# RG-LRU output projection: where the low halves of the last two y chunks are made, and the order in which TensorE consumes the y chunks

A Trainium2 kernel in raw Bass, reviewed for correctness before it was run.

## The reference

~~~python
import jax, jax.numpy as jnp
from jax import lax
import numpy as np
D_MODEL = 1024
BATCH = 1
SEQ = 128
DEPTH = 2
DEC_BATCH = 1
DEC_SEQ = 256
PAST_LEN = 128
GRID_W = 64
N_MIXERS = 2
EPS = 1e-6
N_MOD = 9
D_FF = 2816
FFN_RES = 0.5
D_RNN = 1280
RG_BLOCKS = 10
RG_BLOCK = D_RNN // RG_BLOCKS
CONV_W = 4
CONV_PAD_L = (CONV_W - 1) // 2
RG_C = 8.0
GLA_HEADS = 4
GLA_QK = D_MODEL // 2
GLA_V = D_MODEL
GLA_DK = GLA_QK // GLA_HEADS
GLA_DV = GLA_V // GLA_HEADS
GLA_RANK = 16
GLA_TAU = 16.0
GLA_CHUNK = 32
GLA_IN = 2 * GLA_QK + 2 * GLA_V + 2 * GLA_RANK
kernel_name = "hybrid_rglru_gla_diffusion_step"
def rms_norm(x, g):
    xf = x.astype(jnp.float32)
    y = xf * lax.rsqrt(jnp.mean(xf * xf, axis=-1, keepdims=True) + EPS)
    return (y * g.astype(jnp.float32)).astype(x.dtype)
def ada_mod(cvec, w, b):
    m = jax.nn.silu(cvec) @ w + b
    return m.reshape(-1, 1, N_MOD, D_MODEL)
def modulated(x, mod, gains, j):
    return rms_norm(x, gains[j]) * (1.0 + mod[:, :, 3 * j + 1]) + mod[:, :, 3 * j]
def swiglu(h, w_in, w_out):
    g, u = jnp.split(h @ w_in, 2, axis=-1)
    return (jax.nn.silu(g) * u) @ w_out
def half_ffn(x, mod, gains, j, w_in, w_out):
    return x + FFN_RES * mod[:, :, 3 * j + 2] * swiglu(modulated(x, mod, gains, j), w_in, w_out)
def centred_dwconv(x, w, b):
    y = lax.conv_general_dilated(x, w[:, None, :], window_strides=(1,),
                                 padding=[(CONV_PAD_L, CONV_W - 1 - CONV_PAD_L)],
                                 dimension_numbers=('NWC', 'WIO', 'NWC'),
                                 feature_group_count=x.shape[-1])
    return y + b
def rglru_scan(xc, w_a, b_a, w_i, b_i, lam, h0, reverse):
    bsz, t_len, _ = xc.shape
    f32 = jnp.float32
    xf = xc.astype(f32)
    xb = xf.reshape(bsz, t_len, RG_BLOCKS, RG_BLOCK)
    r = jax.nn.sigmoid(jnp.einsum('btnk,nkj->btnj', xb, w_a.astype(f32)).reshape(bsz, t_len, D_RNN) + b_a.astype(f32))
    gi = jax.nn.sigmoid(jnp.einsum('btnk,nkj->btnj', xb, w_i.astype(f32)).reshape(bsz, t_len, D_RNN) + b_i.astype(f32))
    log_a = -RG_C * r * jax.nn.softplus(-lam.astype(f32))
    a = jnp.exp(log_a)
    u = jnp.sqrt(-jnp.expm1(2.0 * log_a)) * (gi * xf)
    def step(h, inp):
        a_t, u_t = inp
        h = a_t * h + u_t
        return h, h
    h_last, hs = lax.scan(step, h0.astype(f32), (a.swapaxes(0, 1), u.swapaxes(0, 1)), reverse=reverse)
    return hs.swapaxes(0, 1), h_last
def rglru_mixer(h, w_in, conv_w, conv_b, w_a, b_a, w_i, b_i, lam, w_out, h0_f, h0_b):
    gate_br, x_br = jnp.split(h @ w_in, 2, axis=-1)
    xc = centred_dwconv(x_br, conv_w, conv_b)
    y_f, s_f = rglru_scan(xc, w_a[0], b_a[0], w_i[0], b_i[0], lam[0], h0_f, False)
    y_b, s_b = rglru_scan(xc, w_a[1], b_a[1], w_i[1], b_i[1], lam[1], h0_b, True)
    y = (y_f + y_b).astype(h.dtype) * jax.nn.gelu(gate_br)
    return y @ w_out, jnp.stack([s_f, s_b], axis=1)
def gla_chunked(q, k, v, log_g, s0):
    bsz, t_len, n_h = q.shape[0], q.shape[1], q.shape[2]
    n_chunks = t_len // GLA_CHUNK
    def chunk(a):
        return a.reshape((bsz, n_chunks, GLA_CHUNK) + a.shape[2:])
    q, k, v, log_g = chunk(q), chunk(k), chunk(v), chunk(log_g)
    b = jnp.cumsum(log_g, axis=2)
    b_last = b[:, :, -1:]
    causal = jnp.tril(jnp.ones((GLA_CHUNK, GLA_CHUNK), dtype=bool))[None, None, :, :, None, None]
    rel = jnp.where(causal, b[:, :, :, None] - b[:, :, None, :], -jnp.inf)
    scores = jnp.einsum('bnihd,bnjhd,bnijhd->bnhij', q, k, jnp.exp(rel))
    o_intra = jnp.einsum('bnhij,bnjhv->bnihv', scores, v)
    u = jnp.einsum('bnchk,bnchv->bnhkv', k * jnp.exp(b_last - b), v)
    a_chunk = jnp.exp(b_last[:, :, 0])
    def step(s, inp):
        a_n, u_n = inp
        return a_n[..., None] * s + u_n, s
    s_final, s_enter = lax.scan(step, s0, (jnp.moveaxis(a_chunk, 1, 0), jnp.moveaxis(u, 1, 0)))
    s_enter = jnp.moveaxis(s_enter, 0, 1)
    o_inter = jnp.einsum('bnchk,bnhkv->bnchv', q * jnp.exp(b), s_enter)
    return (o_intra + o_inter).reshape(bsz, t_len, n_h, v.shape[-1]), s_final
def gla_mixer(h, w_in, w_g2, b_g, g_norm, w_out, s0_f, s0_b):
    bsz, t_len, _ = h.shape
    f32 = jnp.float32
    proj = h @ w_in
    q, k, v, r, z_f, z_b = jnp.split(proj, [GLA_QK, 2 * GLA_QK, 2 * GLA_QK + GLA_V,
                                          2 * GLA_QK + 2 * GLA_V, 2 * GLA_QK + 2 * GLA_V + GLA_RANK], axis=-1)
    q = q.astype(f32).reshape(bsz, t_len, GLA_HEADS, GLA_DK) * (GLA_DK ** -0.5)
    k = k.astype(f32).reshape(bsz, t_len, GLA_HEADS, GLA_DK)
    v = v.astype(f32).reshape(bsz, t_len, GLA_HEADS, GLA_DV)
    def log_gate(z, w2, bias):
        zz = z.astype(f32) @ w2.astype(f32) + bias.astype(f32)
        return (-jax.nn.softplus(-zz) / GLA_TAU).reshape(bsz, t_len, GLA_HEADS, GLA_DK)
    def flip(t):
        return jnp.flip(t, axis=1)
    o_f, s_f = gla_chunked(q, k, v, log_gate(z_f, w_g2[0], b_g[0]), s0_f.astype(f32))
    o_b, s_b = gla_chunked(flip(q), flip(k), flip(v), flip(log_gate(z_b, w_g2[1], b_g[1])), s0_b.astype(f32))
    o = o_f + flip(o_b)
    o = o * lax.rsqrt(jnp.mean(o * o, axis=-1, keepdims=True) + EPS) * g_norm.astype(f32).reshape(GLA_HEADS, GLA_DV)
    o = o.reshape(bsz, t_len, GLA_V).astype(h.dtype) * jax.nn.silu(r)
    return o @ w_out, jnp.stack([s_f, s_b], axis=1)
def to_col_major(x, rows):
    bsz, t_len, d = x.shape
    return x.reshape(bsz, rows, GRID_W, d).swapaxes(1, 2).reshape(bsz, t_len, d)
def from_col_major(x, rows):
    bsz, t_len, d = x.shape
    return x.reshape(bsz, GRID_W, rows, d).swapaxes(1, 2).reshape(bsz, t_len, d)
def setup_inputs(seed: int = 0) -> dict:
    key = jax.random.key(seed)
    ks = iter(jax.random.split(key, 32))
    n_a = (DEPTH + 1) // 2
    n_b = DEPTH // 2
    f32 = jnp.float32
    def nrm(shape, scale):
        return jax.random.normal(next(ks), shape, f32) * scale
    x_prompt = nrm((BATCH, SEQ, D_MODEL), 1.0)
    x_sample = nrm((DEC_BATCH, DEC_SEQ, D_MODEL), 1.0)
    c = nrm((DEC_BATCH, D_MODEL), 1.0)
    state_rglru = nrm((DEC_BATCH, n_a, 2, D_RNN), 1.0)
    state_gla = nrm((DEC_BATCH, n_b, 2, GLA_HEADS, GLA_DK, GLA_DV), 1.0)
    c_ctx = nrm((D_MODEL,), 1.0)
    ada_w = nrm((DEPTH, D_MODEL, N_MOD * D_MODEL), 0.5 * D_MODEL ** -0.5)
    ada_b = nrm((DEPTH, N_MOD * D_MODEL), 0.02)
    norm_g = 1.0 + nrm((DEPTH, 3, D_MODEL), 0.05)
    ffn_w_in = nrm((DEPTH, 2, D_MODEL, 2 * D_FF), D_MODEL ** -0.5)
    ffn_w_out = nrm((DEPTH, 2, D_FF, D_MODEL), D_FF ** -0.5)
    rg_w_in = nrm((n_a, D_MODEL, 2 * D_RNN), D_MODEL ** -0.5)
    rg_conv_w = nrm((n_a, CONV_W, D_RNN), CONV_W ** -0.5)
    rg_conv_b = nrm((n_a, D_RNN), 0.02)
    rg_w_a = nrm((n_a, 2, RG_BLOCKS, RG_BLOCK, RG_BLOCK), RG_BLOCK ** -0.5)
    rg_b_a = nrm((n_a, 2, D_RNN), 0.02)
    rg_w_i = nrm((n_a, 2, RG_BLOCKS, RG_BLOCK, RG_BLOCK), RG_BLOCK ** -0.5)
    rg_b_i = nrm((n_a, 2, D_RNN), 0.02)
    a_init = jax.random.uniform(next(ks), (n_a, 2, D_RNN), f32, minval=0.9, maxval=0.999) ** (1.0 / RG_C)
    rg_lambda = jnp.log(a_init) - jnp.log1p(-a_init)
    rg_w_out = nrm((n_a, D_RNN, D_MODEL), D_RNN ** -0.5)
    gla_w_in = nrm((n_b, D_MODEL, GLA_IN), D_MODEL ** -0.5)
    gla_w_g2 = nrm((n_b, 2, GLA_RANK, GLA_QK), GLA_RANK ** -0.5)
    gla_b_g = nrm((n_b, 2, GLA_QK), 0.02)
    gla_norm = 1.0 + nrm((n_b, GLA_V), 0.05)
    gla_w_out = nrm((n_b, GLA_V, D_MODEL), GLA_V ** -0.5)
    final_norm = 1.0 + nrm((D_MODEL,), 0.05)
    return {"x_prompt": x_prompt, "x_sample": x_sample, "c": c, "state_rglru": state_rglru,
            "state_gla": state_gla, "c_ctx": c_ctx, "ada_w": ada_w, "ada_b": ada_b, "norm_g": norm_g,
            "ffn_w_in": ffn_w_in, "ffn_w_out": ffn_w_out, "rg_w_in": rg_w_in, "rg_conv_w": rg_conv_w,
            "rg_conv_b": rg_conv_b, "rg_w_a": rg_w_a, "rg_b_a": rg_b_a, "rg_w_i": rg_w_i, "rg_b_i": rg_b_i,
            "rg_lambda": rg_lambda, "rg_w_out": rg_w_out, "gla_w_in": gla_w_in, "gla_w_g2": gla_w_g2,
            "gla_b_g": gla_b_g, "gla_norm": gla_norm, "gla_w_out": gla_w_out, "final_norm": final_norm}
def reference(x_prompt, x_sample, c, state_rglru, state_gla, c_ctx, ada_w, ada_b, norm_g, ffn_w_in, ffn_w_out,
              rg_w_in, rg_conv_w, rg_conv_b, rg_w_a, rg_b_a, rg_w_i, rg_b_i, rg_lambda, rg_w_out,
              gla_w_in, gla_w_g2, gla_b_g, gla_norm, gla_w_out, final_norm):
    rows = x_sample.shape[1] // GRID_W
    n_prompt = x_prompt.shape[0]
    rg_states, gla_states = [], []
    xp, xs = x_prompt, x_sample
    for i in range(DEPTH):
        mod_p = ada_mod(c_ctx, ada_w[i], ada_b[i])
        mod_s = ada_mod(c, ada_w[i], ada_b[i])
        xp = half_ffn(xp, mod_p, norm_g[i], 0, ffn_w_in[i, 0], ffn_w_out[i, 0])
        xs = half_ffn(xs, mod_s, norm_g[i], 0, ffn_w_in[i, 0], ffn_w_out[i, 0])
        hp = modulated(xp, mod_p, norm_g[i], 1)
        hs = modulated(xs, mod_s, norm_g[i], 1)
        j = i // N_MIXERS
        if i % N_MIXERS == 0:
            rg = (rg_w_in[j], rg_conv_w[j], rg_conv_b[j], rg_w_a[j], rg_b_a[j], rg_w_i[j], rg_b_i[j],
                  rg_lambda[j], rg_w_out[j])
            zero = jnp.zeros((n_prompt, D_RNN), jnp.float32)
            yp, st = rglru_mixer(hp, *rg, zero, zero)
            ys, _ = rglru_mixer(hs, *rg, state_rglru[:, j, 0], state_rglru[:, j, 1])
            rg_states.append(st.astype(x_prompt.dtype))
        else:
            gl = (gla_w_in[j], gla_w_g2[j], gla_b_g[j], gla_norm[j], gla_w_out[j])
            zero = jnp.zeros((n_prompt, GLA_HEADS, GLA_DK, GLA_DV), jnp.float32)
            yp, st = gla_mixer(hp, *gl, zero, zero)
            ys_cm, _ = gla_mixer(to_col_major(hs, rows), *gl, state_gla[:, j, 0], state_gla[:, j, 1])
            ys = from_col_major(ys_cm, rows)
            gla_states.append(st.astype(x_prompt.dtype))
        xp = xp + mod_p[:, :, 5] * yp
        xs = xs + mod_s[:, :, 5] * ys
        xp = half_ffn(xp, mod_p, norm_g[i], 2, ffn_w_in[i, 1], ffn_w_out[i, 1])
        xs = half_ffn(xs, mod_s, norm_g[i], 2, ffn_w_in[i, 1], ffn_w_out[i, 1])
    y_prompt = rms_norm(xp, final_norm)
    y_sample = rms_norm(xs, final_norm)
    new_state_rglru = jnp.stack(rg_states, axis=1)
    new_state_gla = jnp.stack(gla_states, axis=1)
    return (y_prompt, y_sample, new_state_rglru, new_state_gla)
_drawn_inputs = setup_inputs
def setup_inputs(seed=0):
    import zlib
    import numpy as np
    out = dict(_drawn_inputs(seed))
    spreads = {}
    factors = {'state_gla': 6.757, 'rg_b_a': 8.0, 'rg_b_i': 7.551, 'gla_b_g': 5.195, 'gla_norm': 6.323}
    for name, (base, spread) in spreads.items():
        noise = np.random.default_rng([zlib.crc32(name.encode()), seed]).standard_normal(out[name].shape)
        drawn = base * np.exp(spread * noise) if base else spread * noise
        out[name] = __import__('jax').numpy.asarray(drawn.astype(out[name].dtype))
    for name, factor in factors.items():
        out[name] = (out[name] * factor).astype(out[name].dtype)
    return out
~~~

## The kernel before

This version passed the check below.

Parts that the change does not touch are left out, as marked.

~~~python
from contextlib import ExitStack
import numpy as np
import concourse.bass as bass
from concourse import mybir
F32 = mybir.dt.float32
F32R = mybir.dt.float32r
U8 = mybir.dt.uint8
ACT = mybir.ActivationFunctionType
ALU = mybir.AluOpType
P = 128
D = 1024
DC = D // P
TP, TS = 128, 256
T = TP + TS
GROUPS = [(0, TP, 0), (TP, TS, 1)]
GRID_W = 64
ROWS = TS // GRID_W
EPS = 1e-6
N_MOD = 9
DF = 2816
FC = DF // P
DR = 1280
RC = DR // P
CW = 4
HEADS = 4
DV = 256
RANK = 16
TAU = 16.0
QSCALE = float(P) ** -0.5
NT = T // P
LEVELS = [64, 32, 16, 8, 4, 2, 1]
NLEV = len(LEVELS)
RG_SEQ = [("x", 0), ("x", 1), ("x", 2), ("x", 3), ("x", 4), ("g", 0), ("x", 5), ("b", 0), ("g", 2), ("x", 6),
          ("b", 1), ("g", 3), ("x", 7), ("b", 2), ("g", 4), ("b", 3), ("x", 8), ("b", 4), ("g", 5), ("x", 9),
          ("g", 6), ("b", 5), ("b", 6), ("b", 7), ("g", 7), ("b", 8), ("b", 9), ("g", 8)]
RG_AT = {item: n for n, item in enumerate(RG_SEQ)}
GATE_PAIRS = (0, 8)
GATES_BEFORE = [0, 4, 7, 10, 13, 16, 19, 22, 25, 29]
X_BANK = [0, 1, 2, 3, 0, 1, 0, 1, 0, 1]
X_AFTER_CONV = {4: 1, 5: 2, 6: 5, 7: 6, 8: 7, 9: 8}
B_BANK = [2, 3, 2, 3, 2, 3, 0, 2, 3, 1]
B_AFTER_CONV = {0: 3, 1: 4, 6: 9, 9: 10}
B_AFTER_GELU = {2: 1, 3: 2, 4: 3, 5: 4, 7: 5, 8: 6}
# ... lines 44 to 47 left out
RING = 4
KH = FC // 2
WMAX = KH * P
PHASES = [("ffn_in0", 2 * FC, DC * P), ("ffn_out0", 2 * DC, WMAX), ("rg", len(RG_SEQ), DC * P),
# ... lines 52 to 56 left out
BASE, WIDTH, COUNT = {}, [], {}
# ... lines 58 to 61 left out
BLOCKS = len(WIDTH)
ADA_PER_LAYER = N_MOD * DC
ADA_START = 2 * DC
ADA_TURNS = (FC - 2) // 4
ADA_TURN = [6, 4, 4]
ADA_LAST = [2, 4, 4]
ADA_IN = [ADA_TURNS * ADA_TURN[f] + ADA_LAST[f] for f in range(3)]
ADA_OUT = 2 * DC
ADA_OUT_AT = [0, 0, 1, 1, 1, 2, 1, 1, 1, 2, 1, 1, 1, 1, 1, 1]
assert sum(ADA_OUT_AT) == ADA_OUT
assert ADA_START + sum(ADA_IN) + 3 * ADA_OUT == 2 * ADA_PER_LAYER
ADA_BY_DVE = (3, 5)
ADA_BY_PE = (0, 1, 2, 4, 6, 7)
ADA_PE = 2 * len(ADA_BY_PE)
ADA_RING = 2
SMALL = {}
# ... lines 78 to 83 left out
SMALL_W = _at
def build(nc, d):
    ctx = ExitStack()
    def sb(name, shape, dt=F32, scope=None):
        return (scope or ctx).enter_context(nc.sbuf_tensor(name, shape, dt))
    def sem(name):
        return ctx.enter_context(nc.semaphore(name))
    with ctx:
# ... lines 92 to 173 left out
        WZ = (DC - 1) * 2 * RANK + P
        wz_hi = sb("wz_hi", [P, WZ], F32R, ctx)
        wz_lo = sb("wz_lo", [P, WZ], F32R, ctx)
        bank = [ctx.enter_context(nc.psum_tensor(f"bank{i}", [P, 512], F32)) for i in range(4)]
        wide = ctx.enter_context(nc.psum_tensor("wide", [P, 1024], F32))
        bank += [wide[:, 0:512], wide[:, 512:1024]]
        bank += [ctx.enter_context(nc.psum_tensor(f"bank{i}", [P, 512], F32)) for i in (6, 7)]
# ... lines 181 to 211 left out
        w_hi = sem("w_hi")
        w_split = sem("w_split")
        w_used = sem("w_used")
        drained = sem("drained")
        ada_loaded = [sem(f"ada_loaded{s}") for s in range(ADA_RING)]
# ... lines 217 to 231 left out
        dve_seq = sem("dve_seq")
        act_seq = sem("act_seq")
        sq_made = sem("sq_made")
        sq_added = sem("sq_added")
        sum_done = sem("sum_done")
        std_ready = sem("std_ready")
        sq_ready = sem("sq_ready")
        factor_ready = sem("factor_ready")
        rinv_ready = sem("rinv_ready")
        y_ready = sem("y_ready")
        hhi_ready = sem("hhi_ready")
        h_ready = sem("h_ready")
        silu_ready = sem("silu_ready")
        ahi_ready = sem("ahi_ready")
        a_ready = sem("a_ready")
        tap_ready = sem("tap_ready")
        conv_step = sem("conv_step")
        conv_done = sem("conv_done")
        xchi_ready = sem("xchi_ready")
        xc_ready = sem("xc_ready")
        gate_done = sem("gate_done")
        tanh_a = sem("tanh_a")
        tanh_i = sem("tanh_i")
        gate_read = sem("gate_read")
        rg_root = sem("rg_root")
        rg_p = sem("rg_p")
        rg_q = sem("rg_q")
        rg_u = sem("rg_u")
        rg_first = sem("rg_first")
        rg_cut = sem("rg_cut")
        rg_scanned = sem("rg_scanned")
        rg_kept = sem("rg_kept")
        rg_sum = sem("rg_sum")
        rg_yc = sem("rg_yc")
        rg_yhi = sem("rg_yhi")
        rg_yready = sem("rg_yready")
        rgc_ready = sem("rgc_ready")
        gelu_ready = sem("gelu_ready")
        z_done = sem("z_done")
        z_copied = sem("z_copied")
        zz_done = sem("zz_done")
        sp_ready = sem("sp_ready")
        zz_drained = sem("zz_drained")
        b_ready = sem("b_ready")
        v_copied = sem("v_copied")
        d_ready = sem("d_ready")
        e_ready = sem("e_ready")
        qkt_ready = sem("qkt_ready")
        s_done = sem("s_done")
        s_drained = sem("s_drained")
        bl_ready = sem("bl_ready")
        ei_ready = sem("ei_ready")
        kbar_ready = sem("kbar_ready")
        qe_ready = sem("qe_ready")
        q_ready = sem("q_ready")
        ofactor = sem("ofactor")
        obc = sem("obc")
        kt_done = sem("kt_done")
        kt_copied = sem("kt_copied")
        u_done = sem("u_done")
        u_copied = sem("u_copied")
        st_ready = sem("st_ready")
        o_done = sem("o_done")
        o_copied = sem("o_copied")
        r_copied = sem("r_copied")
        state_out = sem("state_out")
        r_tanh = sem("r_tanh")
        v_taken = sem("v_taken")
        half_g = sem("half_g")
        osum_done = sem("osum_done")
        ostd = sem("ostd")
        osg = sem("osg")
        og = sem("og")
# ... lines 305 to 319 left out
        LATE = 4
        STAGE_BEFORE = [None, "ffn_out0", "rg_out", "ffn_out1", "ffn_out2", "gla_out", "ffn_out3"]
# ... lines 322 to 331 left out
        ZZ_AT = [(0, 1, 2, 3), (4, 5), (6, 7), ()]
        zz_tmp = [tmp_a[:, 0, 0:T], tmp_a[:, 1, 0:T], ss[:, :], sq[:, :]]
        V_BANKS = [0, 1, 2, 3, 6, 7]
# ... lines 335 to 339 left out
        TURN_AT, STATE_AT, OUT_AT, SUM_AT = [8, 10, 11, 13], [9, 11, 12, 14], [9, 11, 12, 14], [10, 12, 14]
        GAIN_AT = [10, 12, 14]
        GLA_OUT_BANK = [0, 2, 3, 1]
# ... lines 343 to 350 left out
        def _(sp):
# ... lines 352 to 355 left out
            def phase(name, src):
                base = BASE[name]
                start = 0 if base else 1
                with sp.Fori(start, COUNT[name] // RING) as i:
                    for b in range(RING):
                        sp.wait_ge(w_split, RING * i + (base + b - RING + 1))
                        load_block(src, i, b)
            sp.dma_start(small[:, :], d["small"]).then_inc(small_loaded, 16)
# ... lines 364 to 379 left out
            for n, (kind, m) in enumerate(RG_SEQ):
                s, g = n % RING, len(gates_of(m))
                sp.wait_ge(w_split, BASE["rg"] + n - RING + 1)
                if kind == "g":
                    sp.dma_start(raw[:, s, 0:g * 4 * P].rearrange("p (a k) -> p a k", a=g),
# ... lines 385 to 404 left out
        def _(pool):
# ... lines 406 to 408 left out
            pool.memset(reset[:, :], 1.0).then_inc(consts, 1)
            pool.wait_ge(consts, 3)
            pool.memset(reset[:, :].rearrange("p (n t) -> p n t", t=P)[:, :, 0:1], 0.0).then_inc(consts, 1)
            def ada_run(first, n):
                with pool.Fori(0, n // ADA_RING) as i:
                    for b in range(ADA_RING):
                        pool.wait_ge(ada_used, ADA_RING * i + (first + b - ADA_RING + 1))
                        pool.wait_ge(consts, 1)
                        pool.dma_start(ada_raw[:, b, :],
                                       d["ada_w"][bass.ds(ADA_RING * i + (first + b), 1)].rearrange("a p k -> p (a k)")
                                       ).then_inc(ada_loaded[b], 16)
            def ada_load(n):
                pool.wait_ge(ada_used, n - ADA_RING + 1)
                pool.dma_start(ada_raw[:, n % ADA_RING, :], d["ada_w"][n]).then_inc(ada_loaded[n % ADA_RING], 16)
            def low_y(m):
                pool.wait_ge(rg_yhi, m + 1)
                nc.gpsimd.tensor_tensor(y_lo[:, m, :], y32[:, m, :], y_hi[:, m, :].bitcast(F32),
                                        ALU.subtract).then_inc(rg_yready, 1)
            n_ada = ADA_START
            for f in (0, 1, 2):
                ada_run(n_ada, ADA_IN[f])
                n_ada += ADA_IN[f]
                if f == 0:
                    pool.wait_ge(w_used, BASE["ffn_out0"])
                    pool.dma_start(mask_in, d["masks"]).then_inc(masks_loaded, 16)
                for n in range(n_ada, n_ada + ADA_OUT):
                    ada_load(n)
                n_ada += ADA_OUT
                if f == 0:
                    for m in range(RC):
                        pool.wait_ge(rg_scanned, 2 * m + 2)
                        s = s_slot[m % len(s_slot)]
                        nc.gpsimd.tensor_copy(rg_state[:, 0, m:m + 1], s[:, 0, TP - 1:TP])
                        nc.gpsimd.tensor_copy(rg_state[:, 1, m:m + 1], s[:, 1, 0:1]).then_inc(rg_kept, 1)
                        if m >= 2:
                            low_y(m - 2)
                    for m in (RC - 2, RC - 1):
                        low_y(m)
            for hd in range(HEADS):
                pool.wait_ge(b_ready, 2 * hd + 2)
                for l, s in enumerate(LEVELS):
                    n = hd * NLEV + l
                    if n >= 4:
                        pn = n - 4
                        pool.wait_ge(s_done, pn // NLEV * (NLEV + 1) + pn % NLEV + 2)
                    f, b = (bcum[:, hd, j, :].rearrange("p (n h s) -> p n h s", h=2, s=s) for j in range(2))
                    eq, ek = (e_slot[n % 4][:, j, :].rearrange("p (n h s) -> p n h s", h=2, s=s) for j in range(2))
                    nb = T // (2 * s)
                    ref_f = f[:, :, 0, s - 1:s].to_broadcast([P, nb, s])
                    ref_b = b[:, :, 1, 0:1].to_broadcast([P, nb, s])
                    nc.gpsimd.tensor_tensor(eq[:, :, 1, :], f[:, :, 1, :], ref_f, ALU.subtract)
                    nc.gpsimd.tensor_tensor(eq[:, :, 0, :], b[:, :, 0, :], ref_b, ALU.subtract)
                    nc.gpsimd.tensor_tensor(ek[:, :, 0, :], ref_f, f[:, :, 0, :], ALU.subtract)
                    nc.gpsimd.tensor_tensor(ek[:, :, 1, :], ref_b, b[:, :, 1, :], ALU.subtract).then_inc(d_ready, 1)
        @block.tensor
        def _(pe):
            def tile(out, slot, ks, hi, lo, start, stop, at=0):
                for j, k in enumerate(ks):
                    w = slice((at + j) * P, (at + j + 1) * P)
                    pe.matmul(out, w_hi_sb[:, slot, w], hi[k], start=start and j == 0, stop=False)
                    pe.matmul(out, w_hi_sb[:, slot, w], lo[k], start=False, stop=False)
                    last = pe.matmul(out, w_lo_sb[:, slot, w], hi[k], start=False,
                                     stop=stop and j == len(ks) - 1)
                return last
            h_chunks = ([h_hi[:, k, :] for k in range(DC)], [h_lo[:, k, :] for k in range(DC)])
            a_chunks = ([a_hi[:, k, :] for k in range(FC)], [a_lo[:, k, :] for k in range(FC)])
            y_chunks = ([y_hi[:, k, :] for k in range(RC)], [y_lo[:, k, :] for k in range(RC)])
            def keep_busy(n):
                for _ in range(n):
                    pe.matmul(bank[7][:, 0:P], ones[:, :], ident, start=True, stop=True)
            def first_sums(q):
                pe.wait_ge(sq_added, (DC - 2) * (q + 1))
                for t in range(NT):
                    pe.matmul(sum_ps[:, t:t + 1], ss[:, t * P:(t + 1) * P], ones[:, 0:1], start=t == 0, stop=False)
            def norm_sums(q):
                if q:
                    first_sums(q)
                    keep_busy(4)
                if q == 0:
                    pe.wait_ge(sq_ready, 1)
                    for t in range(NT):
                        pe.matmul(sum_ps[:, t:t + 1], ss[:, t * P:(t + 1) * P], ones[:, 0:1], start=t == 0, stop=False)
                else:
                    pe.wait_ge(sq_sample, q)
                for t in (1, 2, 0):
                    if t == 0:
                        pe.wait_ge(sq_ready, q + 1)
                    last = pe.matmul(sum_ps[:, t:t + 1], sq_last[:, t * P:(t + 1) * P], ones[:, 0:1], start=False,
                                     stop=t == 0)
                last.then_inc(sum_done, 1)
            def spread_factor(q):
                pe.wait_ge(factor_ready, q + 1)
                for t in range(NT):
                    last = pe.matmul(rinv[:, t * P:(t + 1) * P], rstd[:, t:t + 1].to_broadcast([P, P]), ident,
                                     start=True, stop=True)
                last.then_inc(rinv_ready, 1)
            def norm(q):
# ... lines 506 to 508 left out
                if q < 6:
                    keep_busy(9)
            def arriving(base, ks, chunks, hi_ready, ready, n0, early=5, bank=bank, together=RING):
                for b in range(together):
                    pe.wait_ge(w_split, base + b + 1)
                for k in range(early):
                    w = slice(k * P, (k + 1) * P)
                    pe.wait_ge(hi_ready, n0 + k + 1)
                    if k == 0 and hi_ready is hhi_ready:
                        pe.wait_ge(h_prompt, n0 // DC + 1)
                    for b in range(together):
                        pe.matmul(bank[b][:, 0:T], w_hi_sb[:, b, w], chunks[0][k], start=k == 0, stop=False)
                        pe.matmul(bank[b][:, 0:T], w_lo_sb[:, b, w], chunks[0][k], start=False, stop=False)
                    pe.wait_ge(ready, n0 + k + 1)
                    for b in range(together):
                        pe.matmul(bank[b][:, 0:T], w_hi_sb[:, b, w], chunks[1][k], start=False, stop=False)
                pe.wait_ge(ready, n0 + len(ks))
                for b in range(together):
                    tile(bank[b][:, 0:T], b, ks[early:], *chunks, False, True, early).then_inc(w_used, 1)
                for b in range(together, RING):
                    pe.wait_ge(w_split, base + b + 1)
                    tile(bank[b][:, 0:T], b, ks, *chunks, True, True).then_inc(w_used, 1)
            def one_tile_blocks(name, chunks, ks, hi_ready, ready, n0, early=5, together=RING):
                base, n = BASE[name], COUNT[name]
# ... lines 533 to 537 left out
                with pe.Fori(1, n // RING) as i:
                    for b in range(RING):
                        pe.wait_ge(drained, RING * i + (base + b - RING + 1))
                        pe.wait_ge(w_split, RING * i + (base + b + 1))
                        tile(bank[b][:, 0:T], b, ks, *chunks, True, True).then_inc(w_used, 1)
            def mod_row(k):
                n = ADA_BY_PE.index(k)
# ... lines 545 to 559 left out
            def first_tiles(together):
                def part(k):
# ... lines 562 to 565 left out
                    for b in range(together):
                        if k == 0:
                            pe.wait_ge(w_split, b + 1)
                        pe.matmul(bank[b][:, 0:T], w_hi_sb[:, b, w], h_chunks[0][k], start=k == 0, stop=False)
                        pe.matmul(bank[b][:, 0:T], w_lo_sb[:, b, w], h_chunks[0][k], start=False, stop=False)
                    pe.wait_ge(h_ready, k + 1)
                    for b in range(together):
                        last = pe.matmul(bank[b][:, 0:T], w_hi_sb[:, b, w], h_chunks[1][k], start=False, stop=k == DC - 1)
                        if k == DC - 1:
                            last.then_inc(w_used, 1)
                pe.wait_ge(csil_ready, 1)
                mod_row(0)
# ... lines 578 to 599 left out
                for b in range(together, RING):
                    pe.wait_ge(w_split, b + 1)
                    tile(bank[b][:, 0:T], b, range(DC), *h_chunks, True, True).then_inc(w_used, 1)
            def ffn_out(f):
                base, n = BASE[f"ffn_out{f}"], COUNT[f"ffn_out{f}"]
                with pe.Fori(0, n // RING) as i:
                    for b in range(RING):
# ... lines 607 to 609 left out
                        if b == 1:
                            pe.wait_ge(a_ready, FC * (f + 1))
                        pe.wait_ge(w_split, RING * i + (base + b + 1))
                        tile(bank[t][:, 0:T], b, range(KH * half, KH * half + KH), *a_chunks,
                             half == 0, half == 1).then_inc(w_used, 1)
            def ffn(f, q):
                if q:
# ... lines 617 to 622 left out
            base = BASE["rg"]
            pe.wait_ge(drained, base)
            arriving(base, range(DC), h_chunks, hhi_ready, h_ready, DC, DC - 1, bank, RING - 1)
            for n, (kind, m) in enumerate(RG_SEQ):
                if n < RING:
                    continue
                pe.wait_ge(w_split, base + n + 1)
                if kind == "g":
                    for mm in gates_of(m):
                        pe.wait_ge(xc_ready, mm + 1)
                        at = 4 * (mm - m)
                        for t, out in enumerate((6, 7, 4, 5)):
                            if mm and t == 0:
                                pe.wait_ge(gate_read, 4 * mm)
                            if mm and t == 2:
                                pe.wait_ge(rg_p, mm)
                            last = tile(bank[out][:, 0:T], n % RING, [0], [xc_hi[:, mm % 3, :]], [xc_lo[:, mm % 3, :]],
                                        True, True, at + t)
                            if t == 3 and mm == gates_of(m)[-1]:
                                last.then_inc(w_used, 1)
                            else:
                                last.then_inc(gate_done, 1)
                    continue
                if kind == "x":
                    out = X_BANK[m]
                    pe.wait_ge(conv_done, X_AFTER_CONV[m])
                else:
                    out = B_BANK[m]
                    if m in B_AFTER_CONV:
                        pe.wait_ge(conv_done, B_AFTER_CONV[m])
                    else:
                        pe.wait_ge(gelu_ready, B_AFTER_GELU[m])
                tile(bank[out][:, 0:T], n % RING, range(DC), *h_chunks, True, True).then_inc(w_used, 1)
            base = BASE["rg_out"]
            pe.wait_ge(gate_read, 4 * RC)
            pe.wait_ge(rg_p, RC)
            arriving(base, range(RC), y_chunks, rg_yhi, rg_yready, 0, RC - 2, bank[4:8])
            pe.wait_ge(gelu_ready, RC)
            for b in range(RING, DC):
                pe.wait_ge(w_split, base + b + 1)
                tile(bank[b - RING][:, 0:T], b % RING, range(RC), *y_chunks, True, True).then_inc(w_used, 1)
            ffn(1, 2)
            ffn(2, 3)
            norm(4)
            base = BASE["gla_qk"]
            pe.wait_ge(drained, base)
            arriving(base, range(DC), h_chunks, hhi_ready, h_ready, DC * 4, DC - 1, bank, RING - 1)
            for k in range(DC):
                w = slice(2 * RANK * k, 2 * RANK * k + P)
                pe.matmul(bank[4][:, 0:T], wz_hi[:, w], h_hi[:, k, :], start=k == 0, stop=False)
                pe.matmul(bank[4][:, 0:T], wz_hi[:, w], h_lo[:, k, :], start=False, stop=False)
                last = pe.matmul(bank[4][:, 0:T], wz_lo[:, w], h_hi[:, k, :], start=False, stop=k == DC - 1)
            last.then_inc(z_done, 1)
            for b in range(RING, DC):
                pe.wait_ge(drained, base + b - RING + 1)
                pe.wait_ge(w_split, base + b + 1)
                tile(bank[b % RING][:, 0:T], b % RING, range(DC), *h_chunks, True, True).then_inc(w_used, 1)
                if b == RING:
                    pe.wait_ge(z_copied, 1)
                    pe.wait_ge(wg2_loaded, 16)
                for u in ZZ_AT[b - RING]:
                    hd, dr = u // 2, u % 2
                    if u >= 4:
                        pe.wait_ge(zz_drained, u - 3)
                    pe.matmul(bank[4 + u % 4][:, 0:T], wg2[:, dr, hd * P:(hd + 1) * P], zT, start=True,
                              stop=True).then_inc(zz_done, 1)
            def value_part(b, t):
                base = BASE["gla_v"]
                if t == 0:
                    pe.wait_ge(w_split, base + b + 1)
                    if b == 0:
                        pe.wait_ge(drained, base)
                s = b % RING
                tok = slice(t * P, (t + 1) * P)
                if b == 0 and t == NT - 1:
                    pe.wait_ge(zz_drained, 2 * HEADS)
                for half in range(2):
                    out = bank[V_BANKS[2 * t + half]][:, :]
                    c = slice(512 * half, 512 * half + 512)
                    pe.matmul(out, h_hi[:, b, tok], w_hi_sb[:, s, c], start=b == 0, stop=False)
                    pe.matmul(out, h_hi[:, b, tok], w_lo_sb[:, s, c], start=False, stop=False)
                    last = pe.matmul(out, h_lo[:, b, tok], w_hi_sb[:, s, c], start=False, stop=b == DC - 1)
                if t == NT - 1:
                    last.then_inc(w_used, 1)
            def r_part(b, half):
                if half == 0:
                    if b < 2:
                        pe.wait_ge(v_copied, b + 1)
                    else:
                        pe.wait_ge(r_copied, b - 1)
                    pe.wait_ge(w_split, BASE["gla_r"] + b + 1)
                ks = range(DC // 2 * half, DC // 2 * half + DC // 2)
                last = tile(bank[b % 2][:, 0:T], b % RING, ks, *h_chunks, half == 0, half == 1, ks[0])
                if half:
                    last.then_inc(w_used, 1)
            def level(n):
                hd, l = divmod(n, NLEV + 1)
# ... lines 720 to 728 left out
                for t in range(NT):
                    tok = slice(t * P, (t + 1) * P)
                    last = pe.matmul(bank[4 + n % 2][:, tok], e[:, 1, tok], e[:, 0, tok], start=True, stop=True)
                last.then_inc(s_done, 1)
            def turn_keys(hd):
# ... lines 734 to 825 left out
            for b in range(RING - 1):
                pe.wait_ge(w_split, base + b + 1)
            for k in range(DC):
                if k == 4:
# ... lines 830 to 837 left out
                for b in range(RING - 1):
                    last = pe.matmul(bank[GLA_OUT_BANK[b]][:, 0:T], w_hi_sb[:, b, w], og_chunks[1][k], start=False,
                                     stop=k == DC - 1)
                    if k == DC - 1:
                        last.then_inc(w_used, 1)
            pe.wait_ge(r_copied, DC)
            for b in range(RING - 1, DC):
                pe.wait_ge(w_split, base + b + 1)
                if b >= RING:
                    pe.wait_ge(drained, base + b - RING + 1)
                tile(bank[GLA_OUT_BANK[b % RING]][:, 0:T], b % RING, range(DC), *og_chunks, True, True).then_inc(w_used, 1)
            ffn(3, 5)
            norm(6)
        @block.scalar
        def _(act):
            A = nc.scalar.activation
            seq = Seq(act, act_seq)
            def hi_of(n, i=None, per=0):
# ... lines 856 to 858 left out
                if i is not None or n >= RING:
                    act.wait_ge(w_used, off * RING + (n - RING + 1))
                w = WIDTH[n]
                A(w_hi_sb[:, s, 0:w], raw[:, s, 0:w], ACT.Copy).then_inc(w_hi, 1)
            def ahead(n):
                if n + RING < BLOCKS:
# ... lines 865 to 948 left out
            def ffn_in(f):
                base = BASE[f"ffn_in{f}"]
                def turn(i):
                    off = 0 if i is None else i
                    for p in range(2):
                        pp = FC - 2 + p if i is None else p
                        act.wait_ge(w_used, off * RING + (base + 2 * pp + 1))
                        A(tmp_b[:, p, 0:T], bank[2 * p][:, 0:T], ACT.Silu).then_inc(silu_ready, 1)
                        for b in range(2):
# ... lines 958 to 1024 left out
            def r_gate(b):
                act.wait_ge(w_used, BASE["gla_r"] + b + 1)
                A(sr[:, b, :], bank[b % 2][:, 0:T], ACT.Tanh, scale=0.5).then_inc(r_tanh, 1)
            def high_og(m):
# ... lines 1029 to 1046 left out
            def centre_tap(m):
                act.wait_ge(w_used, base + RG_AT["x", m] + 1)
                if m >= 4:
                    act.wait_ge(rg_p, m - 3)
                A(xc[:, m % 4, :], bank[X_BANK[m]][:, 0:T], ACT.Identity, bias=conv_b[:, m:m + 1],
                  scale=conv_w[:, m, 1:2]).then_inc(tap_ready, 1)
            def high_xc(m):
# ... lines 1054 to 1056 left out
                elif m > 3:
                    act.wait_ge(w_used, base + block_of(m - 3) + 1)
                A(xc_hi[:, m % 3, :], xc[:, m % 4, :], ACT.Copy).then_inc(xchi_ready, 1)
            def gates(m):
# ... lines 1061 to 1067 left out
                for dr in range(2):
                    if dr == 1 and m == gates_of(RG_SEQ[n][1])[-1]:
                        act.wait_ge(w_used, base + n + 1)
                    else:
                        act.wait_ge(gate_done, GATES_BEFORE[m] + 3 + dr)
# ... lines 1073 to 1085 left out
            def gelu(m):
                act.wait_ge(w_used, base + RG_AT["b", m] + 1)
                A(gate[:, m, :], bank[B_BANK[m]][:, 0:T], ACT.Gelu_apprx_tanh).then_inc(gelu_ready, 1)
            def high_y(m):
                act.wait_ge(rg_yc, m + 1)
                A(y_hi[:, m, :], y32[:, m, :], ACT.Copy).then_inc(rg_yhi, 1)
            centre_tap(0)
            ahead(base + 0)
# ... lines 1094 to 1193 left out
            high_y(9)
            act.wait_ge(rg_kept, RC)
            act.dma_start(d["rg_state"], rg_state[:, :, :]).then_inc(state_out, 16)
            only_weights("rg_out", 2, 1)
# ... lines 1198 to 1209 left out
            for b in range(RING, DC):
                n = BASE["gla_qk"] + b
                act.wait_ge(w_used, n + 1)
                act.wait_ge(drained, n)
                A(qk[:, b // 2, b % 2, :], bank[b % RING][:, 0:T], ACT.Copy,
# ... lines 1215 to 1232 left out
            for s in range(2 * DC):
# ... lines 1234 to 1257 left out
                if s == DC - 1:
                    act.wait_ge(w_used, BASE["gla_r"])
                    for j in range(3):
                        A(vt[:, j // 2, 512 * (j % 2):512 * (j % 2) + 512], bank[V_BANKS[j]][:, :], ACT.Copy
# ... lines 1262 to 1277 left out
        def _(dve):
            V = nc.vector
            seq = Seq(dve, dve_seq)
            def lo_of(n, i=None):
# ... lines 1282 to 1285 left out
                V.tensor_tensor(w_lo_sb[:, s, 0:w], raw[:, s, 0:w], w_hi_sb[:, s, 0:w].bitcast(F32),
                                ALU.subtract).then_inc(w_split, 1)
            def ahead(n):
                if n + RING < BLOCKS:
# ... lines 1290 to 1432 left out
            def ffn_in(f, ada=None):
# ... lines 1434 to 1444 left out
                def pair(i, p):
# ... lines 1446 to 1454 left out
                    dve.wait_ge(silu_ready, off * 4 + (FC * f + pp + 1))
                    dve.wait_ge(w_used, off * 2 * RING + (base + 2 * pp + 2))
                    dve.wait_ge(w_split, off * 2 * RING + min(base + 2 * pp + RING + 1, BLOCKS))
                    V.tensor_tensor(tmp_a[:, two, :], tmp_b[:, two, :], bank[2 * two + 1][:, 0:T],
                                    ALU.mult).then_inc(drained, 2)
# ... lines 1460 to 1467 left out
                    lo, hi = (b[:, at, :].rearrange("p a t -> p (a t)") for b in (a_lo, a_hi))
                    V.tensor_tensor(lo, tmp_a[:, two, :], hi.bitcast(F32), ALU.subtract).then_inc(a_ready, 1)
                    if ada is not None and i is not None:
                        for b in range(sum(split[0:p]) + 1, sum(split[0:p + 1])):
# ... lines 1472 to 1495 left out
            def ffn_out(f, ada=None):
                base = BASE[f"ffn_out{f}"]
                for b in range(2 * DC):
# ... lines 1499 to 1503 left out
                    if b % 2:
                        m = b // 2
                        dve.wait_ge(w_used, base + b + 1)
                        update_x(m, None, m % 2, lambda m, g: halfgate[:, f, m, g:g + 1])
                        n_x[0] += 1
# ... lines 1509 to 1514 left out
            def mixer_out(name, layer, q, norm_q, banks):
                base = BASE[name]
                for b in range(DC):
                    dve.wait_ge(w_used, base + b + 1)
                    update_x(b, q, banks[b % len(banks)], lambda m, g: mod[:, layer, 5 * DC + m, g:g + 1])
                    n_x[0] += 1
# ... lines 1521 to 1573 left out
            def low_xc(m):
                dve.wait_ge(xchi_ready, m + 1)
                V.tensor_tensor(xc_lo[:, m % 3, :], xc[:, m % 4, :], xc_hi[:, m % 3, :].bitcast(F32),
                                ALU.subtract).then_inc(xc_ready, 1)
            def gated(m):
                dve.wait_ge(tanh_i, 2 * m + 2)
# ... lines 1580 to 1613 left out
            def outputs(m):
                dve.wait_ge(rg_sum, m + 1)
                dve.wait_ge(gelu_ready, m + 1)
                V.tensor_tensor(y32[:, m, :], a_slot[m % 4][:, 0, :], gate[:, m, :], ALU.mult).then_inc(rg_yc, 1)
            taps(0)
            ahead(base + 0)
# ... lines 1620 to 1709 left out
            scans(5)
            ahead(base + 24)
            both_ways(5)
            driven(6)
            ahead(base + 25)
            coefficient(7)
            gated(8)
            from_state(6)
            driven(7)
            cut(6)
            outputs(5)
            ahead(base + 26)
            scans(6)
            gated(9)
            ahead(base + 27)
            from_state(7)
            cut(7)
            both_ways(6)
            scans(7)
            coefficient(8)
            driven(8)
            from_state(8)
            coefficient(9)
            driven(9)
            both_ways(7)
            cut(8)
            from_state(9)
            outputs(6)
            scans(8)
            cut(9)
            scans(9)
            both_ways(8)
            outputs(7)
            both_ways(9)
            outputs(8)
            outputs(9)
            V.sem_inc(drained, len(RG_SEQ))
            mixer_out("rg_out", 0, 1, 2, [4, 5, 6, 7, 0, 1, 2, 3])
            norm(2)
            for f in (1, 2):
                ffn_in(f, n_ada)
                take_mods(n_ada, n_ada + ADA_IN[f], n_ada + ADA_IN[f])
                n_ada += ADA_IN[f]
                make_gain(f + 2)
                if f == 1:
                    make_halfgate(1)
                ffn_out(f, n_ada)
                norm(f + 2, n_ada, ADA_OUT)
                n_ada += ADA_OUT
            dve.wait_ge(consts, 4)
            def take_qk(b):
                dve.wait_ge(w_used, BASE["gla_qk"] + b + 1)
                V.tensor_scalar(qk[:, b // 2, b % 2, :], bank[b % RING][:, 0:T], 1.0 if b % 2 else QSCALE, None,
                                ALU.mult).then_inc(drained, 1)
            for b in range(RING):
                take_qk(b)
                ahead(BASE["gla_qk"] + b)
            for b in range(RING, DC):
                ahead(BASE["gla_qk"] + b)
                for u0 in ZZ_AT[b - RING][::2]:
                    hd = u0 // 2
                    if hd:
                        dve.wait_ge(b_ready, u0)
                    for dr in range(2):
                        dve.wait_ge(sp_ready, u0 + dr + 1)
                        V.tensor_scalar(tmp_b[:, dr, 0:T], bank[4 + (u0 + dr) % 4][:, 0:T], gla_b[:, dr, hd:hd + 1],
                                        0.0, ALU.add, ALU.min).then_inc(zz_drained, 1)
                    made = seq.value()
                    for dr in range(2):
                        dve.wait_ge(zz_drained, u0 + dr + 1)
                        lg = tmp_b[:, dr, 0:T]
                        seq.mark(V.tensor_tensor(lg, lg, zz_tmp[(u0 + dr) % 4], ALU.subtract))
                    for dr in range(2):
                        dve.wait_ge(dve_seq, made + dr + 1)
                        back = slice(None, None, -1) if dr else slice(None)
                        V.tensor_tensor_scan(bcum[:, hd, dr, back], reset[:, :], tmp_b[:, dr, 0:T][:, back],
                                             0.0, ALU.mult, ALU.add).then_inc(b_ready, 1)
# ... lines 1787 to 1818 left out
            def take_values(j):
                dve.wait_ge(w_used, BASE["gla_r"])
                V.tensor_copy(vt[:, j // 2, 512 * (j % 2):512 * (j % 2) + 512], bank[V_BANKS[j]][:, :]
                              ).then_inc(v_taken, 1)
# ... lines 1823 to 1841 left out
            def low_og(hd):
                for m in (2 * hd, 2 * hd + 1):
                    dve.wait_ge(oghi, m + 1)
                    V.tensor_tensor(og_lo[:, m, :], sr[:, m, :], og_hi[:, m, :].bitcast(F32),
                                    ALU.subtract).then_inc(og_ready, 1)
            V.tensor_scalar(spare[:, 0:DC], gla_g, 0.5, None, ALU.mult).then_inc(half_g, 1)
            for n in LEVELS_AT[0]:
# ... lines 1849 to 1954 left out
def kernel(**inputs):
# ... lines 1956 to 1959 left out
    d = {k: nc.dram_tensor(f"in_{k}", v.shape, mybir.dt.from_np(v.dtype), kind="ExternalInput").ap()
         for k, v in arrays.items()}
    outs = {"y": (P, DC, T), "rg_state": (P, 2, RC), "gla_state": (HEADS, P, 2, DV)}
    for k, s in outs.items():
        d[k] = nc.dram_tensor(f"out_{k}", s, F32, kind="ExternalOutput").ap()
# ... lines 1965 to 1972 left out
~~~

## The change

The tail of the RG-LRU mixer waits on a chain from VectorE to ScalarE to GpSimd to TensorE for each y chunk. The change makes the low halves of the last two chunks on VectorE, which is idle by then, and signals them through a new semaphore `rg_ylast`. TensorE now feeds only three output banks while chunks 0 to 7 arrive. It then catches up the fourth bank in one run during the wait for the last two chunks, and finally closes all four banks with chunks 8 and 9.

~~~diff
--- before.py
+++ after.py
@@ -264,8 +264,9 @@
         rg_sum = sem("rg_sum")
         rg_yc = sem("rg_yc")
         rg_yhi = sem("rg_yhi")
         rg_yready = sem("rg_yready")
+        rg_ylast = sem("rg_ylast")
         rgc_ready = sem("rgc_ready")
         gelu_ready = sem("gelu_ready")
         z_done = sem("z_done")
         z_copied = sem("z_copied")
@@ -441,10 +442,8 @@
                         nc.gpsimd.tensor_copy(rg_state[:, 0, m:m + 1], s[:, 0, TP - 1:TP])
                         nc.gpsimd.tensor_copy(rg_state[:, 1, m:m + 1], s[:, 1, 0:1]).then_inc(rg_kept, 1)
                         if m >= 2:
                             low_y(m - 2)
-                    for m in (RC - 2, RC - 1):
-                        low_y(m)
             for hd in range(HEADS):
                 pool.wait_ge(b_ready, 2 * hd + 2)
                 for l, s in enumerate(LEVELS):
                     n = hd * NLEV + l
@@ -655,9 +654,24 @@
                 tile(bank[out][:, 0:T], n % RING, range(DC), *h_chunks, True, True).then_inc(w_used, 1)
             base = BASE["rg_out"]
             pe.wait_ge(gate_read, 4 * RC)
             pe.wait_ge(rg_p, RC)
-            arriving(base, range(RC), y_chunks, rg_yhi, rg_yready, 0, RC - 2, bank[4:8])
+            for k in range(RC - 2):
+                w = slice(k * P, (k + 1) * P)
+                pe.wait_ge(rg_yhi, k + 1)
+                for b in range(RING - 1):
+                    if k == 0:
+                        pe.wait_ge(w_split, base + b + 1)
+                    pe.matmul(bank[4 + b][:, 0:T], w_hi_sb[:, b, w], y_chunks[0][k], start=k == 0, stop=False)
+                    pe.matmul(bank[4 + b][:, 0:T], w_lo_sb[:, b, w], y_chunks[0][k], start=False, stop=False)
+                pe.wait_ge(rg_yready, k + 1)
+                for b in range(RING - 1):
+                    pe.matmul(bank[4 + b][:, 0:T], w_hi_sb[:, b, w], y_chunks[1][k], start=False, stop=False)
+            pe.wait_ge(w_split, base + RING)
+            tile(bank[7][:, 0:T], RING - 1, range(RC - 2), *y_chunks, True, False)
+            pe.wait_ge(rg_ylast, 2)
+            for b in range(RING):
+                tile(bank[4 + b][:, 0:T], b, range(RC - 2, RC), *y_chunks, False, True, RC - 2).then_inc(w_used, 1)
             pe.wait_ge(gelu_ready, RC)
             for b in range(RING, DC):
                 pe.wait_ge(w_split, base + b + 1)
                 tile(bank[b - RING][:, 0:T], b % RING, range(RC), *y_chunks, True, True).then_inc(w_used, 1)
@@ -1742,8 +1756,12 @@
             outputs(7)
             both_ways(9)
             outputs(8)
             outputs(9)
+            for m in (RC - 2, RC - 1):
+                dve.wait_ge(rg_yhi, m + 1)
+                V.tensor_tensor(y_lo[:, m, :], y32[:, m, :], y_hi[:, m, :].bitcast(F32),
+                                ALU.subtract).then_inc(rg_ylast, 1)
             V.sem_inc(drained, len(RG_SEQ))
             mixer_out("rg_out", 0, 1, 2, [4, 5, 6, 7, 0, 1, 2, 3])
             norm(2)
             for f in (1, 2):
~~~

## The check

The check is the build for the chip, then a run in the instruction-level simulator with its race detector on. The run must end, and the outputs must be finite and agree with the reference within bounds. The ways it can end:

A. it passes
B. a data race: two accesses to the same memory (SBUF, PSUM or DRAM) that nothing orders, a PSUM bank conflict among them
C. a semaphore race: a wait that different increments can meet, or an increment or clear that is not ordered with a wait and can change what the wait sees
D. deadlock or hang: instructions wait on each other for ever, whether the build finds the cycle, the simulator stops, or the run times out
E. NaN or inf turns up in an output or on the way
F. wrong values: finite, but they differ from the reference by more than the check allows
G. a read of memory that was never written or still holds another tile's data, or an access out of bounds
H. the build refuses the kernel: no space, an operand or instruction that the hardware rules do not allow, or a check of the builder such as low-precision accumulation
I. the chip stops the program with an error

## The review, before the run

**Low halves of y, chunks 8 and 9 (highest risk).** The writer is now VectorE: `dve.wait_ge(rg_yhi, m + 1)`, then `y32 - y_hi` into `y_lo[:, m, :]`.
- `y_hi[m]` comes from ScalarE's `high_y(m)`, whose increment of `rg_yhi` is the one waited on.
- `y32[m]` is VectorE's own earlier write. The Trainium skill page on VectorE says program order alone does not make such a read safe. Here the chain is `outputs(m)` → `rg_yc` → `high_y` → `rg_yhi` → VectorE, so the write has completed.
- TensorE reads `y_lo` and `y_hi` of both chunks only after `pe.wait_ge(rg_ylast, 2)`. That covers `y_hi` transitively, as the old `rg_yready` wait did through GpSimd.

**Counts.**
- `rg_ylast`: two increments, both by VectorE, against one wait for 2.
- `rg_yready`: GpSimd now runs `low_y(m - 2)` for m = 2..9, which is 8 increments. The new loop waits for at most `k + 1` = 8, and no visible wait asks for 10.
- `rg_yhi`: still 10, from ScalarE alone; the waits are at most 8 on TensorE and GpSimd, and 9 and 10 on VectorE.
- `w_used`: four increments in the last loop and four for b = 4..7, eight as before.

**Deadlock.** VectorE now blocks on `high_y(8)` and `high_y(9)`. Those need `rg_yc` of 9 and 10, which `outputs(8)` and `outputs(9)` post earlier in VectorE order. The visible ScalarE work that needs `rg_out` progress, `only_weights("rg_out", 2, 1)`, follows `high_y(9)`. Splits of `rg_out` blocks 0 to 3 are made by VectorE's `ahead(base + 24)` to `ahead(base + 27)`, before the new wait. `V.sem_inc(drained, len(RG_SEQ))` moves later, but TensorE's `rg_out` section has no wait on `drained`. No cycle was found.

**Weights.** BASE of `rg_out` is 44 + 16 + 28 = 88, a multiple of 4, so block b sits in slot b. Blocks 0 to 2 are waited for at k = 0, and block 3 by `pe.wait_ge(w_split, base + RING)`. No slot is released before its last matmul.

**Indices.** The last `tile` has ks = 8, 9 and `at` = 8, so the weight columns are 8P to 10P, within the 10P wide block. The bank 7 run has ks = 0..7 and `at` = 0. Every bank gets all ten chunks with hi·hi, lo·hi and hi·lo once each.

**PSUM.** Banks 4 to 7 are free after `gate_read` of 40 and `rg_p` of 10, as before. Each bank opens with one `start` (k = 0, or `tile(..., True, False)` for bank 7) and closes with `tile(..., False, True, RC - 2)`. The groups lie in different banks, so no start clears another group's written-bits.

**Reuse.** VectorE has already waited for the `ffn_out0` matmuls, so any earlier tenant of `y_lo` that those read is finished. Later tenants follow `w_used` of `rg_out`, which follows `rg_ylast`. GpSimd's reads of `s_slot` precede `low_y(7)`, and ScalarE also waits `rg_kept` for RC. GpSimd reaches its next `ada_run` sooner, but each load still waits on `ada_used`.

**Build and numerics.** The VectorE subtraction has the same form and `bitcast(F32)` as `low_xc`. Both chunks are fully written. Only the fp32 summation order of one bank changes. One more semaphore should fit.

**Least trust.** The omitted buffer declarations. `y_lo[:, 8:10]` might share bytes with something GpSimd still reads. An omitted wait for `rg_yready` of 10 would hang. Nothing shown suggests either.

A 91%, B 3%, C 1%, D 2%, E 0.5%, F 1%, G 0.5%, H 1%, I 0%.

Forecast: A.

## The result

The version passed the check. It also gave the right result on a Trainium2 chip.

## Which parts matter

Each of these was run through the same check:

- the change without its part at lines 659 to 659 (from `arriving(base, range(RC), y_chunks, rg_yhi, rg_yready, 0, RC - 2, bank`) of the kernel before: deadlocked ("DeadlockException: Deadlock detected! / simulate(): machine quiescent with 43 timeline(s) still parked — deadlock: /   core 0 I-2515: parked on DeviceAcquire { device: Engine { engine: PE, component: WAIT_STAGE }, role: OTHER, parts: DeviceParts { mask: 65535, mode: 0 } }")
- the change without its part at lines 1746 to 1746 (from `V.sem_inc(drained, len(RG_SEQ))`) of the kernel before: deadlocked ("DeadlockException: Deadlock detected! / simulate(): machine quiescent with 43 timeline(s) still parked — deadlock: /   core 0 I-2515: parked on DeviceAcquire { device: Engine { engine: PE, component: WAIT_STAGE }, role: OTHER, parts: DeviceParts { mask: 65535, mode: 0 } }")

## Why

The full change passed the check and gave the right result on the chip. Two runs with a part left out deadlocked. They show that the moved producer and the rewritten consumer must come together.

**Who supplies the last two chunks.** GpSimd now stops at `low_y(m - 2)` for m = 2 to 9. That gives chunks 0 to 7 and eight increments of `rg_yready`. VectorE makes the low halves of chunks 8 and 9 and posts `rg_ylast` twice. TensorE waits for at most `k + 1` = 8 on `rg_yready`, then for `pe.wait_ge(rg_ylast, 2)`.

**Run without the new TensorE part.** TensorE keeps the `arriving(...)` call.
- In code order, its `early` loop asks `rg_yready` for 1 to 8. After the loop, `pe.wait_ge(ready, n0 + len(ks))` asks for 0 + 10.
- The holder would be GpSimd. Its last increment comes from `low_y(7)`, inside the loop over `RC`, and the two calls after that loop are gone.
- Eight never reaches ten, so TensorE stops. VectorE has posted `rg_ylast`, but nothing waits on it.

**Run without the new VectorE part.** TensorE runs chunks 0 to 7 and the bank 7 catch-up, then reaches `pe.wait_ge(rg_ylast, 2)`. In VectorE's order, `outputs(9)` is followed directly by `V.sem_inc(drained, len(RG_SEQ))`, so `rg_ylast` stays at 0. VectorE then stops in `mixer_out`, whose `dve.wait_ge(w_used, base + b + 1)` needs the matmuls behind TensorE's wait.

Both messages show an instruction parked on TensorE's wait stage. They name no semaphore, so the two waits above come from counting. Both messages carry the same instruction number, which does not tell the two stalls apart.

**Data order.** VectorE reads `y_hi` after `dve.wait_ge(rg_yhi, m + 1)`. ScalarE posts `rg_yhi` after waiting on `rg_yc`, which `outputs(m)` posts, so VectorE's own write of `y32` is covered as well. TensorE's reads of both halves follow through `rg_ylast`. A wait for 1 there would leave `y_lo` of chunk 9 unordered (not run).

**Why a separate semaphore.** Had VectorE posted `rg_yready`, TensorE's wait for 8 could be met by seven increments from GpSimd and one from VectorE, before `low_y(7)` had finished (not run).

**Weights.** Blocks 0 to 2 are waited for at k = 0, and block 3 by `pe.wait_ge(w_split, base + RING)` before bank 7 starts. Without that line no wait on `w_split` would order slot 3's split against its first read; what would remain is VectorE's code order, where `ahead(base + 27)` stands before the `outputs(7)` that TensorE's wait for chunk 7 leads back to (not run).

**Accumulation.** Banks 4 to 6 start at k = 0, and bank 7 starts in `tile(..., True, False)`. All four close in `tile(..., False, True, RC - 2)`. The final `RC - 2` selects weight columns 8P to 10P. Left at its default of 0, it would multiply chunks 8 and 9 by the weights of chunks 0 and 1 and give wrong values (not run). The `w_used` increments come in the order of banks 4, 5, 6, 7, which is the order in which `mixer_out` reads them.

**Not settled.** The GpSimd deletion was never run by itself, nor was the bank 7 reordering apart from the rest. No timing is shown, so whether the change gains speed is open.

## On a chip

A chip run is reported and gave the right result, so the simulator pass and the chip agree here. What stays open is whether every relative timing of the engines is safe, since one run shows one timing. The Trainium skill's VectorE page says a same-engine read after a write can be stale on silicon without a semaphore, and for `y32` the chain through `rg_yc` and `rg_yhi` closes that.

## The review in hindsight

The forecast was right. Two steps decided it. The first was the recount "8 increments" of `rg_yready` against waits of at most 8, together with two increments of `rg_ylast` against one wait for 2. The second was following VectorE's new wait back through `high_y` to `outputs(8)` and `outputs(9)`, which come earlier in VectorE's own order.

The line "An omitted wait for `rg_yready` of 10 would hang" named the right hazard. The run that kept the old `arriving` call contains exactly such a wait, `pe.wait_ge(ready, n0 + len(ks))`, and it deadlocked.

The other doubt, shared bytes behind `y_lo[:, 8:10]`, was closed only by the pass, since the declarations are left out above. One point could have been added: why `rg_ylast` is its own semaphore instead of two more increments on `rg_yready`. The review counts it but does not say what a shared count would have allowed.

## What to carry to other kernels

When a change moves part of a producer's work to another engine, recount every wait on the old semaphore, including a final wait for the whole count inside a shared helper; here the old helper's wait for ten against eight increments fits the deadlock of that run. Check that the new producer and the new wait arrive together, because leaving out either one deadlocked. Then follow the new producer's own waits back through the other engines and check whether any of them rests on work that comes later in its own code order, since that would close a cycle.
